# A change to a kernel

A Trainium2 kernel in raw Bass. Each change is traced through the code before it is run; then its result is given, and at the end why.

## The inputs

From the reference program:

~~~python
D_MODEL = 1024
BATCH = 1
SEQ = 256
DEPTH = 2
D_CONF = 512
CONF_KERNEL = 31
D_SHORT = 512
SHORT_KERNEL = 3
D_FF_DENSE = 2816
N_EXPERTS = 8
TOP_K = 2
D_FF_EXPERT = 3584
RMS_EPS = 1e-6
LN_EPS = 1e-5
IN_COLS = 2 * D_CONF + 3 * D_SHORT + 2 * D_MODEL
kernel_name = "hybrid_conformer_shortconv_moe_trunk"
_drawn_inputs = setup_inputs
def setup_inputs(seed: int = 0) -> dict:
    key = jax.random.key(seed)
    keys = iter(jax.random.split(key, 64))
    nrm = lambda shape, scale: jax.random.normal(next(keys), shape, jnp.float32) * scale
    gain = lambda n: 1.0 + nrm((n,), 0.02)
    inp = {"x": nrm((BATCH, SEQ, D_MODEL), 1.0)}
    for l in range(DEPTH):
        p = f"l{l}_"
        inp[p + "norm1"] = gain(D_MODEL)
        inp[p + "w_in"] = nrm((D_MODEL, IN_COLS), D_MODEL ** -0.5)
        inp[p + "conv_a"] = nrm((CONF_KERNEL, D_CONF), CONF_KERNEL ** -0.5)
        inp[p + "conv_a_bias"] = nrm((D_CONF,), 0.02)
        inp[p + "ln_a_g"] = gain(D_CONF)
        inp[p + "ln_a_b"] = nrm((D_CONF,), 0.02)
        inp[p + "w_a"] = nrm((D_CONF, D_MODEL), D_CONF ** -0.5)
        inp[p + "conv_b"] = nrm((SHORT_KERNEL, D_SHORT), SHORT_KERNEL ** -0.5)
        inp[p + "w_b"] = nrm((D_SHORT, D_MODEL), D_SHORT ** -0.5)
        inp[p + "w_o"] = nrm((D_MODEL, D_MODEL), D_MODEL ** -0.5)
        inp[p + "norm2"] = gain(D_MODEL)
        if l % 2 == 0:
            inp[p + "ffn_w1"] = nrm((D_MODEL, D_FF_DENSE), D_MODEL ** -0.5)
            inp[p + "ffn_w3"] = nrm((D_MODEL, D_FF_DENSE), D_MODEL ** -0.5)
            inp[p + "ffn_w2"] = nrm((D_FF_DENSE, D_MODEL), D_FF_DENSE ** -0.5)
        else:
            inp[p + "router"] = nrm((D_MODEL, N_EXPERTS), D_MODEL ** -0.5)
            inp[p + "moe_w1"] = nrm((N_EXPERTS, D_MODEL, D_FF_EXPERT), D_MODEL ** -0.5)
            inp[p + "moe_w3"] = nrm((N_EXPERTS, D_MODEL, D_FF_EXPERT), D_MODEL ** -0.5)
            inp[p + "moe_w2"] = nrm((N_EXPERTS, D_FF_EXPERT, D_MODEL), D_FF_EXPERT ** -0.5)
    inp["final_norm"] = gain(D_MODEL)
    return inp
def setup_inputs(seed=0):
    import zlib
    import numpy as np
    out = dict(_drawn_inputs(seed))
    spreads = {}
    factors = {'l0_ln_a_g': 4.146,
     'l0_ln_a_b': 10.0,
     'l1_conv_a_bias': 4.214,
     'l1_ln_a_g': 13.762,
     'l1_ln_a_b': 64.0,
     'final_norm': 21.239,
     'l0_norm2': 4.213,
     'l1_norm2': 4.19,
     'l1_norm1': 2.965}
    for name, (base, spread) in spreads.items():
        noise = np.random.default_rng([zlib.crc32(name.encode()), seed]).standard_normal(out[name].shape)
        drawn = base * np.exp(spread * noise) if base else spread * noise
        out[name] = __import__('jax').numpy.asarray(drawn.astype(out[name].dtype))
    for name, factor in factors.items():
        out[name] = (out[name] * factor).astype(out[name].dtype)
    return out
~~~

## The kernel

This version passes the check below. Parts that the changes do not touch are left out, as marked.

~~~python
from contextlib import ExitStack
import concourse.bass as bass
from concourse import mybir
F32 = mybir.dt.float32
F32R = mybir.dt.float32r
I32 = mybir.dt.int32
ALU = mybir.AluOpType
ACT = mybir.ActivationFunctionType
AX = mybir.AxisListType
P = 128
BANK = 512
UNIT = 2048
# ... lines 13 to 16 left out
class Unit:
    def __init__(self, fixed, item=0, step=0):
        self.n = item * 42 + step * 6 + fixed
        self.first_round = fixed < SPLIT_SLOTS
        self.first_raw_round = fixed < RAW_SLOTS
        self.raw = fixed % RAW_SLOTS
        self.split = fixed % SPLIT_SLOTS
        self.loads = item * 7 + step + (fixed // RAW_SLOTS + 1)
def trunk(nc, ins, out):
    x_in = ins["x"]
    _, SEQ, D = x_in.shape
    TT = SEQ // P
    KD = D // P
# ... lines 30 to 32 left out
    FD = ins["l0_ffn_w1"].shape[1]
    E, _, FE = ins["l1_moe_w1"].shape
    assert TT == 2 and KD == 8 and NC == 4 and CS == C == BANK and D == 2 * BANK
    MOE_CHUNKS = FE // BANK
    assert MOE_CHUNKS == 7 and FE % BANK == 0
    DENSE_CHUNKS = FD // BANK
    assert FD == DENSE_CHUNKS * BANK + BANK // 2
# ... lines 40 to 43 left out
    U_WA = U_WB + 2
    U_WO = U_WA + 2
    MIX_UNITS = U_WO + 4
    FFN_UNITS = 6 * DENSE_CHUNKS + 3
    LAYER_UNITS = MIX_UNITS + FFN_UNITS
# ... lines 49 to 51 left out
    GDENSE = TT * (DENSE_CHUNKS + 1)
    def rows(w, k):
        return w.rearrange("(k p) n -> p k n", p=P)[:, k[0]:k[1], :]
    def layer_units(l):
        w_in = ins[f"l{l}_w_in"]
        out_ = [rows(w_in, (4 * u, 4 * u + 4))[:, :, c:c + BANK] for c in z_cols for u in range(2)]
        for name, tiles in (("w_b", NC), ("w_a", NC), ("w_o", KD)):
            out_ += [rows(ins[f"l{l}_{name}"], (j, j + 2)) for j in range(0, tiles, 2)]
        return out_
    def dense_units():
        w1, w3, w2 = (ins[f"l0_ffn_{n}"] for n in ("w1", "w3", "w2"))
        out_ = []
        for c in range(DENSE_CHUNKS):
# ... lines 65 to 68 left out
        last = BANK * DENSE_CHUNKS
        out_ += [rows(w, (0, KD))[:, :, last:FD] for w in (w1, w3)]
        out_ += [rows(w2, (4 * DENSE_CHUNKS - 4 + 2 * u, 4 * DENSE_CHUNKS - 2 + 2 * u)) for u in range(2)]
        out_ += [rows(w2, (4 * DENSE_CHUNKS, FD // P))]
# ... lines 73 to 77 left out
    with ExitStack() as ctx:
        def sb(name, shape, dt=F32):
            return ctx.enter_context(nc.sbuf_tensor(name, [P] + shape, dt))
# ... lines 81 to 91 left out
        actT_hi = sb("actT_hi", [KD, SEQ], F32R)
        actT_lo = sb("actT_lo", [KD, SEQ], F32R)
# ... lines 94 to 102 left out
        params = [sb(f"params{l}", [NPAR]) for l in range(2)]
        gain = sb("gain", [D])
        ident = sb("ident", [P])
        mean_of = sb("mean_of", [P])
        ones = sb("ones", [P])
        before = sb("before", [P])
        sumsq = sb("sumsq", [10])
        rstd = sb("rstd", [10])
# ... lines 111 to 118 stand in the diff
        logits = sb("logits", [TT, E])
        pair_gt = sb("pair_gt", [TT, E, E])
        pair_eq = sb("pair_eq", [TT, E, E])
        rank = sb("rank", [TT, E])
        chosen = sb("chosen", [TT, E])
        top = sb("top", [TT])
        prob = sb("prob", [TT, E])
        total = sb("total", [TT])
# ... lines 127 to 142 left out
        ps = ctx.enter_context(nc.psum_tensor("ps", [P, 8, BANK], F32))
# ... lines 144 to 148 left out
        x_landed = [sem(f"x_landed{t}") for t in range(2)]
# ... lines 150 to 190 left out
        x_ready = sem("x_ready")
        dve_step = sem("dve_step")
# ... lines 193 to 197 left out
        router_hi_ready = sem("router_hi_ready")
        router_ready = sem("router_ready")
        logits_done = sem("logits_done")
# ... lines 201 to 204 left out
        items_ready = sem("items_ready")
# ... lines 206 to 221 left out
        RESIDUALS = 3
        scatter_banks = ((2, 3), (5, 7))
        block = ctx.enter_context(nc.Block())
        def moe_unit(kind, i, c, u):
            if kind != "down":
                at = u + (0 if kind == "w1" else 2)
                return Unit(MOE0 + at, i) if isinstance(c, int) and c == 0 else Unit(MOE0 - 2 + at, i, c)
            if isinstance(c, int) and c == MOE_CHUNKS:
                return Unit(MOE0 + 6 * MOE_CHUNKS - 2 + u, i)
            return Unit(MOE0 + 2 + u, i, c)
        def items_of(eng):
            eng.wait_ge(items_ready, 1)
# ... lines 234 to 246 left out
        def load_gain(eng, k):
            if k:
                eng.wait_ge(h_ready, 2 * k)
            eng.dma_start(gain[:, :], norms[k].rearrange("(a d) -> a d", a=1).to_broadcast([P, D])
                          ).then_inc(gain_landed if k else first_gain_landed, 16)
        @block.sync
        def _(eng):
            def load(u, src):
                if not u.first_raw_round:
                    eng.wait_ge(unit_lo, u.n - (RAW_SLOTS - 1))
                k = src.shape[1]
# ... lines 258 to 269 stand in the diff
                        for u in range(2):
                            cols = slice(0, BANK) if isinstance(c, int) else bass.ds(c * BANK, BANK)
                            load(moe_unit(kind, i, c, u), w[e, :, 4 * u:4 * u + 4, cols])
                def down(c):
                    for u in range(2):
                        load(moe_unit("down", i, c, u), moe_down[e, :, bass.ds(4 * (c - 1) + 2 * u, 2), :])
                up(0)
                with eng.Fori(1, MOE_CHUNKS) as c:
# ... lines 278 to 292 left out
        def _(eng):
            step = [0]
            def done(ins_):
                step[0] += 1
                ins_.then_inc(pool_step, 1)
                eng.wait_ge(pool_step, step[0])
# ... lines 299 to 324 left out
            with nc.allow_non_contiguous_dma(reason="the router's rows are eight floats"):
                eng.dma_start(router[:, :, :], ins["l1_router"].rearrange("(k p) e -> p k e", p=P)
                              ).then_inc(router_landed, 16)
            for l in range(2):
                load_gain(eng, 2 * l + 1)
                if l:
                    eng.wait_ge(lnsilu_ready, NC * l)
                for n in range(ACT_TAPS):
                    c = DVE_TILES + n % (NC - DVE_TILES)
                    acc = conv_a[:, c, :]
                    if n < NC - DVE_TILES:
                        eng.wait_ge(tap_ready, ACT_TAPS * l + n + 1)
                        eng.tensor_scalar(acc, tap(n), params[l][:, BIAS + c:BIAS + c + 1], None,
                                          ALU.add).then_inc(tap_added, 1)
                    else:
                        eng.wait_ge(tap_added, ACT_TAPS * l + n + 1 - (NC - DVE_TILES))
                        eng.wait_ge(tap_ready, ACT_TAPS * l + n + 1)
                        eng.tensor_tensor(acc, acc, tap(n), ALU.add).then_inc(tap_added, 1)
                load_gain(eng, 2 * l + 2)
        @block.scalar
        def _(eng):
            def hi(u):
                eng.wait_ge(raw_landed[u.raw], u.loads * 16)
                if not u.first_round:
                    eng.wait_ge(unit_done, u.n - (SPLIT_SLOTS - 1))
                nc.scalar.activation(w_hi[u.split][:, :], raw[u.raw][:, :], ACT.Copy).then_inc(unit_hi, 1)
            def norm(k, t):
                if k == 0:
                    eng.wait_ge(x_landed[t], 16)
                elif k < 4:
                    eng.wait_ge(x_ready, 4 * (k - 1) + 2 * t + 2)
                nc.scalar.activation(h[:, t, :], x[:, t, :], ACT.Square, scale=float(D) ** -0.5,
                                     accum_out=sumsq[:, 2 * k + t:2 * k + t + 1]).then_inc(sumsq_ready, 1)
            def transposed_hi(r, t):
                eng.wait_ge(tT_done, 2 * r + t + 1)
                for b in range(2):
                    nc.scalar.activation(actT_hi[:, 4 * b:4 * b + 4, P * t:P * t + P],
                                         ps[:, 4 + 2 * t + b, :].rearrange("p (k n) -> p k n", k=4),
                                         ACT.Copy).then_inc(tT_hi, 1)
            def norm_block(k, r, m):
                norm(k, 0)
                hi(Unit(m + 1))
                transposed_hi(r, 0)
                norm(k, 1)
                transposed_hi(r, 1)
                hi(Unit(m + 2))
            def chunk_banks(k):
                return 2 * (k % 3)
            def from_z(l, k, func, dst, ready, free=None):
                eng.wait_ge(unit_done, LAYER_UNITS * l + 2 * k + 2)
                if free is not None:
                    eng.wait_ge(*free)
                for t in range(TT):
                    last = nc.scalar.activation(dst(t), ps[:, chunk_banks(k) + t, :], func)
                    if ready is not gate_ready or t == TT - 1:
                        last.then_inc(ready, 1)
            def mixer(l):
                U = LAYER_UNITS * l
                made = [0]
                def taps(count):
                    for n in range(made[0], min(made[0] + count, ACT_TAPS)):
# ... lines 386 to 391 left out
                        nc.scalar.activation(tap(n), convin_a[:, c, k:k + SEQ], ACT.Copy,
                                             scale=params[l][:, k * NC + c:k * NC + c + 1]).then_inc(tap_ready, 1)
                        made[0] = n + 1
                for j in range(3, 6):
                    hi(Unit(U + j))
                from_z(l, A_GATE, ACT.Sigmoid, lambda t: gates[:, t, BANK:2 * BANK], sig_ready,
                       (g_ready, GDENSE) if l else None)
                hi(Unit(U + 6))
                if l == 0:
                    for m in range(2):
                        eng.wait_ge(paramsT_done, m + 1)
                        nc.scalar.activation(params[m][:, :], ps[:, 6 + m, 0:NPAR], ACT.Copy).then_inc(params_ready, 1)
                hi(Unit(U + 7))
                from_z(l, S_C, ACT.Copy, lambda t: gates[:, t, 0:BANK], c_ready)
                for t in range(TT):
# ... lines 407 to 411 left out
                    nc.scalar.activation(convin_a[:, :, KA - 1 + P * t:KA - 1 + P * t + P],
                                         ps[:, 6 + t, :].rearrange("p (c n) -> p c n", c=NC),
                                         ACT.Copy).then_inc(convin_a_ready, 1)
                for j in range(8, 12):
                    hi(Unit(U + j))
                    taps(TAPS_PER_UNIT)
                from_z(l, S_B, ACT.Copy, lambda t: b_tok[:, t, :], b_ready)
                for t in range(TT):
# ... lines 420 to 422 left out
                    nc.scalar.activation(convin_b[:, :, KB - 1 + P * t:KB - 1 + P * t + P],
                                         ps[:, 6 + t, :].rearrange("p (c n) -> p c n", c=NC),
                                         ACT.Copy).then_inc(convin_b_ready, 1)
                for k in range(G0, NZ - 1):
                    for j in range(2):
                        hi(Unit(U + 2 * k + 2 + j))
# ... lines 429 to 434 left out
                nc.scalar.activation(branch_hi[1][:, :, :], conv_b[:, :, :], ACT.Copy).then_inc(branch_hi_ready[1], 1)
                hi(Unit(U + U_WB))
# ... lines 437 to 440 left out
                hi(Unit(U + U_WB + 1))
# ... lines 442 to 446 left out
                hi(Unit(U + U_WA))
# ... lines 448 to 454 left out
                nc.scalar.activation(branch_hi[0][:, :, :].rearrange("p c n -> p (c n)"), act,
                                     ACT.Copy).then_inc(branch_hi_ready[0], 1)
                hi(Unit(U + U_WA + 1))
                hi(Unit(U + U_WO))
                transposed_hi(3 * l + 1, 0)
                hi(Unit(U + U_WO + 1))
                hi(Unit(U + U_WO + 2))
                transposed_hi(3 * l + 1, 1)
                hi(Unit(U + U_WO + 3))
            def chunk_silu(done_n, g, nt, width):
                eng.wait_ge(unit_done, done_n)
                if not (isinstance(g, int) and g == 0):
                    eng.wait_ge(g_ready, g)
                for t in range(nt):
                    nc.scalar.activation(silu[:, t, 0:width], ps[:, 4 + t, 0:width], ACT.Silu).then_inc(silu_ready, 1)
            def gT_high(g, nt, width):
                for t in range(nt):
                    eng.wait_ge(gT_done, g + t + 1)
                    k = width // P
                    nc.scalar.activation(gT_hi[:, 0:k, P * t:P * t + P],
                                         ps[:, 4 + t, 0:width].rearrange("p (k n) -> p k n", k=k),
                                         ACT.Copy).then_inc(gT_hi_ready, 1)
            def dense():
                F = MIX_UNITS
                hi(Unit(F + 3))
                chunk_silu(F + 2, 0, TT, BANK)
                for c in range(1, DENSE_CHUNKS):
                    b = F + 6 * c - 2
                    for j in range(4):
                        hi(Unit(b + j))
                    chunk_silu(b + 2, TT * c, TT, BANK)
                    hi(Unit(b + 4))
                    gT_high(TT * (c - 1), TT, BANK)
                    hi(Unit(b + 5))
                b = F + 6 * DENSE_CHUNKS - 2
                hi(Unit(b))
                hi(Unit(b + 1))
                chunk_silu(b + 1, TT * DENSE_CHUNKS, TT, BANK // 2)
                hi(Unit(b + 2))
                gT_high(TT * (DENSE_CHUNKS - 1), TT, BANK)
                hi(Unit(b + 3))
# ... lines 496 to 509 stand in the diff
            hi(Unit(LAYER_UNITS))
            norm_block(2, 3, LAYER_UNITS)
            mixer(1)
            hi(Unit(MOE0))
            norm_block(3, 5, MOE0)
            eng.wait_ge(shifted_ready, 1)
            nc.scalar.activation(prob[:, :, :], logits[:, :, :], ACT.Exp).then_inc(exp_ready, 1)
            def up(i, c, skip=0):
                units = [moe_unit(kind, i, c, u) for kind in ("w1", "w3") for u in range(2)]
                for u in units[skip:]:
                    hi(u)
                chunk_silu(units[1].n + 1, i * MOE_CHUNKS + (c + GDENSE), 1, BANK)
            def gathered_hi(i):
                for b in range(2):
                    eng.wait_ge(gather_done, i * 2 + b + 1)
                    nc.scalar.activation(actT_hi[:, 4 * b:4 * b + 4, 0:P],
                                         ps[:, 2 + b, :].rearrange("p (k n) -> p k n", k=4),
                                         ACT.Copy).then_inc(hsel_hi_ready, 1)
            def copy_y(i):
                eng.wait_ge(unit_done, moe_unit("down", i, MOE_CHUNKS, 1).n + 1)
                for b in range(2):
                    nc.scalar.activation(y_sb[:, b, :], ps[:, b, :], ACT.Copy).then_inc(y_copied, 1)
# ... lines 532 to 534 left out
            def body(i, following):
                def chunk(c):
                    up(i, c)
                    hi(moe_unit("down", i, c, 0))
                    gT_high(i * MOE_CHUNKS + (c + (GDENSE - 1)), 1, BANK)
                    hi(moe_unit("down", i, c, 1))
                chunk(1)
                eng.wait_ge(selT_done, i + 1)
                nc.scalar.activation(selT[:, :], ps[:, 5, 0:SEQ], ACT.Copy).then_inc(selT_ready, 1)
                with eng.Fori(2, MOE_CHUNKS) as c:
                    chunk(c)
                hi(moe_unit("down", i, MOE_CHUNKS, 0))
                gT_high(i * MOE_CHUNKS + (MOE_CHUNKS + GDENSE - 1), 1, BANK)
                if following is None:
                    hi(moe_unit("down", i, MOE_CHUNKS, 1))
                    copy_y(i)
                else:
                    j = following()[0]
                    hi(moe_unit("down", i, MOE_CHUNKS, 1))
                    gathered_hi(j)
                    for u in range(2):
                        hi(moe_unit("w1", j, 0, u))
# ... lines 557 to 564 stand in the diff
            step = [0]
            def done(ins_):
                step[0] += 1
                ins_.then_inc(dve_step, 1)
                eng.wait_ge(dve_step, step[0])
            def lo(u):
                eng.wait_ge(raw_landed[u.raw], u.loads * 16)
                eng.wait_ge(unit_hi, u.n + 1)
                nc.vector.tensor_tensor(w_lo[u.split][:, :], raw[u.raw][:, :], w_hi[u.split][:, :],
                                        ALU.subtract).then_inc(unit_lo, 1)
            def norm(k, t):
                s = 2 * k + t
                eng.wait_ge(sumsq_ready, s + 1)
                a, y, w = (m[:, s:s + 1] for m in (sumsq, rstd, newton))
                done(nc.vector.tensor_scalar(a, a, RMS_EPS, 0.5, ALU.add, ALU.mult))
                done(nc.vector.tensor_scalar(y.bitcast(I32), a.bitcast(I32), -0.5, float(0x5F3759DF - (1 << 22)),
                                             ALU.mult, ALU.add))
                for n in range(3):
                    done(nc.vector.scalar_tensor_tensor(out=w, in0=y, scalar=a, in1=y, op0=ALU.mult, op1=ALU.mult))
                    if n < 2:
                        done(nc.vector.scalar_tensor_tensor(out=y, in0=w, scalar=-1.5, in1=y, op0=ALU.add, op1=ALU.mult))
                done(nc.vector.tensor_scalar(w, w, -1.0, 1.5, ALU.mult, ALU.add))
                done(nc.vector.tensor_tensor(y, y, w, ALU.mult))
                eng.wait_ge(*((gain_landed, 16 * k) if k else (first_gain_landed, 16)))
                nc.vector.scalar_tensor_tensor(out=h[:, t, :], in0=x[:, t, :], scalar=rstd[:, s:s + 1],
                                               in1=gain[:, :], op0=ALU.mult, op1=ALU.mult).then_inc(h_ready, 1)
            def residual(q, t, end):
# ... lines 592 to 595 left out
                for b in range(2):
                    part = x[:, t, BANK * b:BANK * (b + 1)]
                    nc.vector.tensor_tensor(part, part, ps[:, 2 * t + b, :], ALU.add).then_inc(x_ready, 1)
            def transposed_lo(r, t):
                for b in range(2):
                    eng.wait_ge(tT_hi, 4 * r + 2 * t + b + 1)
                    part = slice(4 * b, 4 * b + 4), slice(P * t, P * t + P)
                    nc.vector.tensor_tensor(actT_lo[:, part[0], part[1]],
                                            ps[:, 4 + 2 * t + b, :].rearrange("p (k n) -> p k n", k=4),
                                            actT_hi[:, part[0], part[1]], ALU.subtract).then_inc(tT_lo, 1)
            def norm_block(k, r, m):
                residual(k - 1, 0, m)
                norm(k, 0)
                residual(k - 1, 1, m)
                transposed_lo(r, 0)
                norm(k, 1)
                lo(Unit(m + 1))
                transposed_lo(r, 1)
                lo(Unit(m + 2))
            def mixer(l):
                U = LAYER_UNITS * l
                par = params[l]
                def product(k, dst, tmp, tmp_ready, ready):
                    eng.wait_ge(unit_done, U + 2 * k + 2)
# ... lines 620 to 625 left out
                def conv_taps(n):
                    for _ in range(min(n, len(taps))):
# ... lines 628 to 635 left out
                        if k == 0:
                            ins_ = nc.vector.tensor_scalar(conv_a[:, c, :], src, w, par[:, BIAS + c:BIAS + c + 1],
                                                           ALU.mult, ALU.add)
                        else:
                            ins_ = nc.vector.scalar_tensor_tensor(out=conv_a[:, c, :], in0=src, scalar=w,
                                                                  in1=conv_a[:, c, :], op0=ALU.mult, op1=ALU.add)
# ... lines 642 to 644 left out
                for j in range(3, 6):
                    lo(Unit(U + j))
                product(A_VAL, a_tok, gates[:, :, BANK:2 * BANK], sig_ready, a_ready)
                for j in range(6, 9):
                    lo(Unit(U + j))
                conv_taps(8)
                lo(Unit(U + 9))
                product(S_X, v_tok, gates[:, :, 0:BANK], c_ready, v_ready)
                conv_taps(6)
                for j in range(10, U_WB):
                    lo(Unit(U + j))
                    conv_taps(6 if j < 14 else 10)
                    if j == 14:
                        eng.wait_ge(convin_b_ready, TT * (l + 1))
                        for k in range(KB):
                            for c in range(NC):
# ... lines 661 to 664 left out
                                else:
                                    eng.wait_ge(conv_b_dve, NC * (KB * l + k - 1) + c + 1)
                                    ins_ = nc.vector.scalar_tensor_tensor(out=conv_b[:, c, :], in0=src, scalar=w,
                                                                          in1=conv_b[:, c, :], op0=ALU.mult, op1=ALU.add)
# ... lines 669 to 676 left out
                lo(Unit(U + U_WB))
# ... lines 678 to 685 left out
                lo(Unit(U + U_WB + 1))
# ... lines 687 to 692 left out
                lo(Unit(U + U_WA))
                eng.wait_ge(branch_hi_ready[0], l + 1)
                nc.vector.tensor_tensor(branch_lo[0][:, :, :].rearrange("p c n -> p (c n)"),
                                        v_tok[:, :, :].rearrange("p t n -> p (t n)"),
                                        branch_hi[0][:, :, :].rearrange("p c n -> p (c n)"),
                                        ALU.subtract).then_inc(branch_lo_ready[0], 1)
                lo(Unit(U + U_WA + 1))
                eng.wait_ge(unit_done, U + U_WA)
                eng.wait_ge(gate_ready, 4 * (l + 1))
                for t in range(TT):
# ... lines 703 to 709 stand in the diff
                    else:
                        eng.wait_ge(unit_done, U + U_WO)
                    for b in range(2):
                        ga = gates[:, t, BANK * b:BANK * (b + 1)]
# ... lines 714 to 719 stand in the diff
                transposed_lo(3 * l + 1, 1)
                lo(Unit(U + U_WO + 3))
            def chunk_g(done_n, g, nt, width):
                eng.wait_ge(unit_done, done_n)
                for t in range(nt):
                    eng.wait_ge(silu_ready, g + t + 1)
                    nc.vector.tensor_tensor(g_tok[:, t, 0:width], ps[:, 6 + t, 0:width], silu[:, t, 0:width],
                                            ALU.mult).then_inc(g_ready, 1)
            def gT_low(g, nt, width):
                k = width // P
                for t in range(nt):
                    eng.wait_ge(gT_hi_ready, g + t + 1)
                    nc.vector.tensor_tensor(gT_lo[:, 0:k, P * t:P * t + P],
                                            ps[:, 4 + t, 0:width].rearrange("p (k n) -> p k n", k=k),
# ... lines 734 to 744 stand in the diff
                    chunk_g(b + 4, TT * c, TT, BANK)
                b = F + 6 * DENSE_CHUNKS - 2
                for j in range(3):
                    lo(Unit(b + j))
                gT_low(TT * (DENSE_CHUNKS - 1), TT, BANK)
                lo(Unit(b + 3))
                chunk_g(b + 2, TT * DENSE_CHUNKS, TT, BANK // 2)
                lo(Unit(b + 4))
# ... lines 753 to 763 stand in the diff
                    done(v.tensor_tensor(pair_gt[:, t], pair_gt[:, t], pair_eq[:, t], ALU.add))
                    done(v.tensor_reduce(rank[:, t, :], pair_gt[:, t], AX.X, ALU.add))
                v.tensor_scalar(chosen[:, :, :], rank[:, :, :], 1.5, None, ALU.is_lt).then_inc(chosen_ready, 1)
                done(v.tensor_reduce(top[:, :], logits[:, :, :], AX.X, ALU.max))
                v.tensor_tensor(logits[:, :, :], logits[:, :, :],
                                top[:, :].rearrange("p (t a) -> p t a", a=1).to_broadcast([P, TT, E]),
                                ALU.subtract).then_inc(shifted_ready, 1)
                eng.wait_ge(chosen_ready, 1)
                eng.wait_ge(exp_ready, 1)
                done(v.tensor_tensor(prob[:, :, :], prob[:, :, :], chosen[:, :, :], ALU.mult))
                done(v.tensor_reduce(total[:, :], prob[:, :, :], AX.X, ALU.add))
                done(v.reciprocal(total[:, :], total[:, :]))
                done(v.tensor_tensor(route[:, :, TT:2 * TT].rearrange("p e t -> p t e"), prob[:, :, :],
                                     total[:, :].rearrange("p (t a) -> p t a", a=1).to_broadcast([P, TT, E]), ALU.mult))
                eng.wait_ge(count_done, 1)
                counts = ps[:, 5, :]
# ... lines 780 to 785 stand in the diff
                done(v.tensor_reduce(over_before[:, :], over_pairs[:, :, :], AX.X, ALU.add))
                done(v.tensor_tensor(over_index[:, :], over[:, :], iota_e[:, :], ALU.mult))
                done(v.tensor_tensor(over_pairs[:, :, :],
                                     iota_e[:, :].rearrange("p (e a) -> p e a", a=1).to_broadcast([P, E, E]),
                                     over_before[:, :].rearrange("p (a j) -> p a j", a=1).to_broadcast([P, E, E]),
                                     ALU.is_equal))
                done(v.tensor_tensor(over_pairs[:, :, :], over_pairs[:, :, :],
                                     over_index[:, :].rearrange("p (a j) -> p a j", a=1).to_broadcast([P, E, E]), ALU.mult))
                done(v.tensor_reduce(items_f[:, 1 + E:1 + 2 * E], over_pairs[:, :, :], AX.X, ALU.add))
                done(v.tensor_copy(items_f[:, 1:1 + E], iota_e[:, :]))
                done(v.tensor_reduce(items_f[:, 0:1], over[:, :], AX.X, ALU.add))
                done(v.tensor_scalar(items_f[:, 0:1], items_f[:, 0:1], float(E), None, ALU.add))
                v.tensor_copy(items[:, :], items_f[:, :]).then_inc(items_ready, 1)
            def select(i, e, group, read_by=None):
                if i is not e:
                    e = eng.value_load(items[0:1, bass.ds(i + 1, 1)], min_val=0, max_val=E - 1)
                if read_by is not None:
# ... lines 803 to 806 left out
                if read_by is not None:
# ... lines 808 to 817 left out
            def add_back(i, t):
                eng.wait_ge(cur_ready, i * 2 + 2)
                for b in range(2):
                    eng.wait_ge(scatter_done, i * 4 + 2 * t + b + 1)
                    part = x[:, t, BANK * b:BANK * (b + 1)]
                    nc.vector.scalar_tensor_tensor(out=part, in0=ps[:, scatter_banks[t][b], :],
                                                   scalar=cur_weight[:, t:t + 1], in1=part,
                                                   op0=ALU.mult, op1=ALU.add).then_inc(x_ready, 1)
            def up(i, c, skip=0, last=4):
                units = [moe_unit(kind, i, c, u) for kind in ("w1", "w3") for u in range(2)]
                for u in units[skip:last]:
                    lo(u)
# ... lines 830 to 835 stand in the diff
                for u in range(2):
                    lo(moe_unit("w1", i, 1, u))
                chunk_g(n, i * MOE_CHUNKS + GDENSE, 1, BANK)
            def body(i, following):
                def chunk(c, ahead=0):
                    n = up(i, c, ahead)
                    lo(moe_unit("down", i, c, 0))
                    gT_low(i * MOE_CHUNKS + (c + (GDENSE - 1)), 1, BANK)
                    lo(moe_unit("down", i, c, 1))
                    chunk_g(n, i * MOE_CHUNKS + (c + GDENSE), 1, BANK)
                chunk(1, 2)
                eng.wait_ge(x_ready, i * 4 + 4 * RESIDUALS)
                nc.vector.tensor_copy(cur_weight[:, :], cur[:, TT:2 * TT]).then_inc(cur_ready, 1)
                if following is not None:
# ... lines 850 to 852 left out
                lo(moe_unit("down", i, MOE_CHUNKS, 0))
                gT_low(i * MOE_CHUNKS + (MOE_CHUNKS + GDENSE - 1), 1, BANK)
                if following is None:
                    lo(moe_unit("down", i, MOE_CHUNKS, 1))
                    for t in range(TT):
                        add_back(i, t)
                else:
                    j = following()[0]
                    lo(moe_unit("down", i, MOE_CHUNKS, 1))
                    gathered_lo(j)
                    up(j, 0, 0, 3)
                    add_back(i, 0)
# ... lines 865 to 880 stand in the diff
            dense()
            lo(Unit(LAYER_UNITS))
            norm_block(2, 3, LAYER_UNITS)
            mixer(1)
            lo(Unit(MOE0))
            norm_block(3, 5, MOE0)
            routing()
            for_items(eng, start, body, 3)
            for t in range(TT):
                norm(4, t)
        @block.tensor
        def _(eng):
            mm = nc.tensor.matmul
            def product(dst, act, w, start, stop):
                (act_hi, act_lo), (wh, wl) = act, w
                mm(dst, act_hi, wh, start=start, stop=False)
                mm(dst, act_hi, wl, start=False, stop=False)
                return mm(dst, act_lo, wh, start=False, stop=stop)
# ... lines 899 to 904 left out
            def up_by_tile(n, r, bank):
                transposes(r, 0, h_ready, norm_of(r) * TT + 1)
                for t in range(TT):
                    for j in range(2):
                        u = Unit(n + j)
                        if j == 0:
                            eng.wait_ge(tT_lo, 4 * r + 2 * t + 2)
                        eng.wait_ge(unit_lo, u.n + 1)
                        for q in range(4):
                            last = product(ps[:, bank + t, :], stationary(act, 4 * j + q, t),
                                           weights(u, BANK * q, BANK * (q + 1)),
                                           start=(j == 0 and q == 0), stop=(j == 1 and q == 3))
                        if t == TT - 1:
# ... lines 918 to 927 stand in the diff
                                       start=(j == 0 and q == 0), stop=(k * j + q == KD - 1))
                last.then_inc(unit_done, 1)
            def norm_of(r):
                return {0: 0, 2: 1, 3: 2, 5: 3}[r]
            def transposes(r, t, ready, value):
                eng.wait_ge(ready, value)
                for k in range(KD):
                    last = nc.tensor.transpose(ps[:, 4 + 2 * t + k // 4, P * (k % 4):P * (k % 4) + P],
# ... lines 936 to 943 left out
            def mixer(l):
                U = LAYER_UNITS * l
                def z(k):
                    for j in range(2):
                        up_unit(Unit(U + 2 * k + j), j, 2 * (k % 3), TT)
                up_by_tile(U, 3 * l, 0)
# ... lines 950 to 971 left out
                up_unit(Unit(U + 2 * NZ - 2), 0, 2 * ((NZ - 1) % 3), TT)
# ... lines 973 to 975 left out
                for c in range(NC):
                    last = mm(ps[:, 6, 0:SEQ], mean_of[:, :], conv_a[:, c, :], start=(c == 0), stop=(c == NC - 1))
                last.then_inc(mean_done, 1)
                up_unit(Unit(U + 2 * NZ - 1), 1, 2 * ((NZ - 1) % 3), TT)
                eng.wait_ge(squares_ready, l + 1)
                for c in range(NC):
                    last = mm(ps[:, 7, 0:SEQ], mean_of[:, :],
# ... lines 983 to 988 left out
                for j in range(2):
                    u = Unit(U + U_WB + j)
# ... lines 991 to 1001 left out
                for t in range(TT):
                    for j in range(2):
                        if t and j:
                            transposes(3 * l + 1, 0, merged_ready, TT * l + 1)
                        last = down_tile(U + U_WA + j, branch[0], 2 * j, t, 4, j == 0, j == 1)
# ... lines 1007 to 1011 left out
                for t, j in ((0, 0), (0, 1), (0, 2), (1, 0), (1, 1), (0, 3), (1, 2), (1, 3)):
# ... lines 1013 to 1016 left out
                    last = down_tile(U + U_WO + j, act, 2 * j, t, 0, j == 0, j == 3)
# ... lines 1018 to 1021 left out
            def down_tile(n, left, k0, t, bank, first, final):
                u = Unit(n)
                eng.wait_ge(unit_lo, n + 1)
                for q in range(2):
                    for b in range(2):
                        last = product(ps[:, bank + 2 * t + b, :], stationary(left, k0 + q, t),
# ... lines 1028 to 1030 left out
            def g_transposes(g, nt, width, silu_count):
                if silu_count is not None:
                    eng.wait_ge(silu_ready, silu_count)
                for t in range(nt):
                    eng.wait_ge(g_ready, g + t + 1)
                    for k in range(width // P):
                        last = nc.tensor.transpose(ps[:, 4 + t, P * k:P * k + P], g_tok[:, t, P * k:P * k + P], ident[:, :])
                    last.then_inc(gT_done, 1)
            def dense():
                F = MIX_UNITS
                up_by_tile(F, 2, 4)
                for j in range(2):
                    up_unit(Unit(F + 2 + j), j, 6, TT)
                for c in range(1, DENSE_CHUNKS):
                    b = F + 6 * c - 2
                    for j in range(2):
                        up_unit(Unit(b + j), j, 4, TT)
                    eng.wait_ge(g_ready, TT * c)
                    up_unit(Unit(b + 2), 0, 6, TT)
                    g_transposes(TT * (c - 1), TT, BANK, TT * (c + 1))
                    up_unit(Unit(b + 3), 1, 6, TT)
                    eng.wait_ge(gT_lo_ready, TT * c)
                    dense_down(b + 4, c == 1, False)
# ... lines 1054 to 1061 stand in the diff
                for t in range(TT):
                    last = down_tile(b + 3, gT, 2, t, 0, False, False)
                    if t:
                        last.then_inc(unit_done, 1)
                    eng.wait_ge(gT_lo_ready, TT * DENSE_CHUNKS + t + 1)
                    down_tile(b + 4, gT, 0, t, 0, False, True).then_inc(unit_done if t else res_tile0_done, 1)
            def dense_down(n, first, final, count=2):
                for j in range(count):
                    u = Unit(n + j)
# ... lines 1071 to 1074 left out
                                last = product(ps[:, 2 * t + b, :], stationary(gT, 2 * j + q, t),
                                               weights(u, D * q + BANK * b, D * q + BANK * (b + 1)),
                                               start=first and j == 0 and q == 0, stop=final)
                    last.then_inc(unit_done, 1)
            def routing():
                transposes(5, 0, h_ready, 3 * TT + 1)
                eng.wait_ge(router_ready, 1)
                for t in range(TT):
# ... lines 1083 to 1091 stand in the diff
                eng.wait_ge(chosen_ready, 1)
                counts = ps[:, 5, :]
                mm(counts[:, 0:E], before[:, :], chosen[:, 0, :], start=True, stop=True)
                mm(counts[:, E:2 * E], ones[:, :], chosen[:, 0, :], start=True, stop=False)
                mm(counts[:, E:2 * E], before[:, :], chosen[:, 1, :], start=False, stop=True)
                mm(counts[:, 2 * E:3 * E], ones[:, :], chosen[:, 0, :], start=True, stop=False)
                mm(counts[:, 2 * E:3 * E], ones[:, :], chosen[:, 1, :], start=False, stop=True).then_inc(count_done, 1)
            def gather(i, b):
                if b == 0:
                    eng.wait_ge(sel_ready, i * TT + TT)
                for k in range(4 * b, 4 * b + 4):
                    for t in range(TT):
                        last = mm(ps[:, 2 + b, P * (k % 4):P * (k % 4) + P], h[:, t, P * k:P * k + P], sel[:, t, :],
# ... lines 1105 to 1120 left out
            def up_w1(i, c):
                for j in range(2):
                    up_unit(moe_unit("w1", i, c, j), j, 4, 1)
            def up_w3(i, c):
                eng.wait_ge(g_ready, g_of(i, c))
                up_unit(moe_unit("w3", i, c, 0), 0, 6, 1)
                if not isinstance(c, int) or c:
                    g_transposes(g_of(i, c) - 1, 1, BANK, g_of(i, c) + 1)
                up_unit(moe_unit("w3", i, c, 1), 1, 6, 1)
            def scatter(i):
                eng.wait_ge(selT_ready, i + 1)
                for t in range(TT):
                    for b in range(2):
                        if t == 0:
                            eng.wait_ge(y_copied, i * 2 + b + 1)
                        mm(ps[:, scatter_banks[t][b], :], selT[:, P * t:P * t + P], y_sb[:, b, :],
                           start=True, stop=True).then_inc(scatter_done, 1)
            def start(i, prepared):
                gather(i, 0)
                gather(i, 1)
# ... lines 1141 to 1146 stand in the diff
                eng.wait_ge(x_ready, i * 4 + 4 * RESIDUALS)
                for t in range(TT):
                    last = nc.tensor.transpose(ps[:, 5, P * t:P * t + P], sel[:, t, :], ident[:, :])
                last.then_inc(selT_done, 1)
                down(i, 1, True)
                with eng.Fori(2, MOE_CHUNKS) as c:
                    up_w1(i, c)
                    up_w3(i, c)
                    down(i, c, False)
                if following is None:
                    g_transposes(g_of(i, MOE_CHUNKS - 1), 1, BANK, None)
                    down(i, MOE_CHUNKS, False, True)
                    scatter(i)
                else:
                    j = following()[0]
                    g_transposes(g_of(i, MOE_CHUNKS - 1), 1, BANK, None)
# ... lines 1163 to 1190 left out
~~~

## The check

Each version is built for the chip and then run in the instruction-level simulator with its race detector on. The run must end, and the outputs must be finite and agree with the reference within bounds. A version can fail by a data race, a semaphore race, a deadlock, NaN or inf, wrong values, a read of memory that it has not written, or a refusal by the build. The simulator fills memory that was never written with NaN and refuses most reads of bytes that still belong to an earlier tile.

## Change 1, to the kernel above

~~~diff
--- before.py
+++ after.py
@@ -111,8 +111,7 @@
         newton = sb("newton", [10])
         ln_eps = sb("ln_eps", [1])
         router = sb("router", [KD, E])
-        router_hi = sb("router_hi", [KD, E], F32R)
-        router_lo = sb("router_lo", [KD, E], F32R)
+        router_parts = sb("router_parts", [KD, 2, E], F32R)
         earlier = sb("earlier", [E, E])
         iota_e = sb("iota_e", [E])
         iota_s = sb("iota_s", [SEQ])
@@ -258,12 +257,12 @@
                 dst = raw[u.raw][:, 0:k * src.shape[2]].rearrange("p (k n) -> p k n", k=k)
                 eng.dma_start(dst, src).then_inc(raw_landed[u.raw], 16)
             x_rows = x_in.rearrange("b (t p) d -> p (b t) d", p=P)
-            for t in range(TT):
-                eng.dma_start(x[:, t, :], x_rows[:, t, :]).then_inc(x_landed[t], 16)
-                if t == 0:
-                    load_gain(eng, 0)
+            eng.dma_start(x[:, 0, :], x_rows[:, 0, :]).then_inc(x_landed[0], 16)
+            load_gain(eng, 0)
             for n, src in enumerate(static_units):
                 load(Unit(n), src)
+                if n == 0:
+                    eng.dma_start(x[:, 1, :], x_rows[:, 1, :]).then_inc(x_landed[1], 16)
             def item(i, e):
                 def up(c):
                     for w, kind in zip(moe_up, ("w1", "w3")):
@@ -496,14 +495,15 @@
                 hi(Unit(b + 4))
                 gT_high(TT * DENSE_CHUNKS, TT, BANK // 2)
             norm(0, 0)
+            hi(Unit(0))
+            transposed_hi(0, 0)
             norm(0, 1)
-            hi(Unit(0))
-            for t in range(TT):
-                transposed_hi(0, t)
-                hi(Unit(t + 1))
+            hi(Unit(1))
+            transposed_hi(0, 1)
+            hi(Unit(2))
             mixer(0)
             eng.wait_ge(router_landed, 16)
-            nc.scalar.activation(router_hi[:, :, :], router[:, :, :], ACT.Copy).then_inc(router_hi_ready, 1)
+            nc.scalar.activation(router_parts[:, :, 0, :], router[:, :, :], ACT.Copy).then_inc(router_hi_ready, 1)
             hi(Unit(MIX_UNITS))
             norm_block(1, 2, MIX_UNITS)
             dense()
@@ -557,8 +557,8 @@
                     copy_y(i)
                     up(j, 0, 2)
             n = for_items(eng, start, body, 3)
-            eng.wait_ge(x_ready, n * 4 + 4 * RESIDUALS)
             for t in range(TT):
+                eng.wait_ge(x_ready, n * 4 + (4 * RESIDUALS - 2 * (TT - 1 - t)))
                 norm(4, t)
         @block.vector
         def _(eng):
@@ -703,7 +703,6 @@
                     for b in range(2):
                         done(nc.vector.tensor_tensor(h[:, t, BANK * b:BANK * (b + 1)], ps[:, 2 * t + b, :],
                                                      gates[:, t, D + BANK * b:D + BANK * (b + 1)], ALU.mult))
-                lo(Unit(U + U_WO))
                 for t in range(TT):
                     if t == 0:
                         eng.wait_ge(ya_tile0_done, l + 1)
@@ -714,6 +713,7 @@
                         done(nc.vector.tensor_tensor(ga, ps[:, 4 + 2 * t + b, :], ga, ALU.mult))
                     nc.vector.tensor_tensor(h[:, t, :], h[:, t, :], gates[:, t, 0:D], ALU.add).then_inc(merged_ready, 1)
                     if t == 0:
+                        lo(Unit(U + U_WO))
                         transposed_lo(3 * l + 1, 0)
                         lo(Unit(U + U_WO + 1))
                 lo(Unit(U + U_WO + 2))
@@ -734,11 +734,12 @@
                                             gT_hi[:, 0:k, P * t:P * t + P], ALU.subtract).then_inc(gT_lo_ready, 1)
             def dense():
                 F = MIX_UNITS
-                lo(Unit(F + 3))
+                for j in range(3, 6):
+                    lo(Unit(F + j))
                 chunk_g(F + 4, 0, TT, BANK)
                 for c in range(1, DENSE_CHUNKS):
                     b = F + 6 * c - 2
-                    for j in range(5):
+                    for j in range(2 if c == 1 else 0, 5):
                         lo(Unit(b + j))
                     gT_low(TT * (c - 1), TT, BANK)
                     lo(Unit(b + 5))
@@ -753,11 +754,13 @@
                 gT_low(TT * DENSE_CHUNKS, TT, BANK // 2)
             def routing():
                 v = nc.vector
-                eng.wait_ge(logits_done, TT)
-                done(v.tensor_copy(logits[:, :, :], ps[:, 4, 0:TT * E].rearrange("p (t e) -> p t e", t=TT)))
                 one = logits[:, :, :].rearrange("p t (e a) -> p t e a", a=1).to_broadcast([P, TT, E, E])
                 other = logits[:, :, :].rearrange("p t (a j) -> p t a j", a=1).to_broadcast([P, TT, E, E])
                 for t in range(TT):
+                    eng.wait_ge(logits_done, t + 1)
+                    parts = ps[:, 4 + t, 0:2 * E]
+                    done(v.tensor_copy(logits[:, t, :], parts[:, E:2 * E]))
+                    done(v.tensor_tensor(logits[:, t, :], parts[:, 0:E], logits[:, t, :], ALU.add))
                     done(v.tensor_tensor(pair_gt[:, t], other[:, t], one[:, t], ALU.is_gt))
                     done(v.tensor_tensor(pair_eq[:, t], other[:, t], one[:, t], ALU.is_equal))
                     done(v.tensor_tensor(pair_eq[:, t], pair_eq[:, t], earlier[:, :, :], ALU.mult))
@@ -780,6 +783,9 @@
                 done(v.scalar_tensor_tensor(out=place[:, :, :], in0=counts[:, 0:TT * E].rearrange("p (t e) -> p t e", t=TT),
                                             scalar=1.0, in1=chosen[:, :, :], op0=ALU.add, op1=ALU.mult))
                 done(v.tensor_scalar(route[:, :, 0:TT].rearrange("p e t -> p t e"), place[:, :, :], -1.0, None, ALU.add))
+            def overflow():
+                v = nc.vector
+                counts = ps[:, 5, :]
                 done(v.tensor_scalar(over[:, :], counts[:, TT * E:TT * E + E], float(P) + 0.5, None, ALU.is_gt))
                 over_j = over[:, :].rearrange("p (a j) -> p a j", a=1).to_broadcast([P, E, E])
                 done(v.tensor_tensor(over_pairs[:, :, :], over_j, earlier[:, :, :], ALU.mult))
@@ -830,6 +836,8 @@
                 return units[3].n + 1
             def start(i, prepared):
                 select(i, i if isinstance(i, int) else None, 0 if isinstance(i, int) else 1)
+                if isinstance(i, int):
+                    overflow()
                 gathered_lo(i)
                 first_g(i, up(i, 0, prepared))
             def first_g(i, n):
@@ -865,16 +873,17 @@
                     n = up(j, 0, 3)
                     add_back(i, 1)
                     first_g(j, n)
-            for t in range(TT):
-                norm(0, t)
+            norm(0, 0)
             lo(Unit(0))
-            for t in range(TT):
-                transposed_lo(0, t)
-                lo(Unit(t + 1))
+            transposed_lo(0, 0)
+            norm(0, 1)
+            lo(Unit(1))
+            transposed_lo(0, 1)
+            lo(Unit(2))
             mixer(0)
             eng.wait_ge(router_landed, 16)
             eng.wait_ge(router_hi_ready, 1)
-            nc.vector.tensor_tensor(router_lo[:, :, :], router[:, :, :], router_hi[:, :, :],
+            nc.vector.tensor_tensor(router_parts[:, :, 1, :], router[:, :, :], router_parts[:, :, 0, :],
                                     ALU.subtract).then_inc(router_ready, 1)
             lo(Unit(MIX_UNITS))
             norm_block(1, 2, MIX_UNITS)
@@ -918,10 +927,12 @@
                             last.then_inc(unit_done, 1)
                         elif j == 0:
                             transposes(r, 1, h_ready, norm_of(r) * TT + 2)
-            def up_unit(u, j, bank, nt, width=BANK):
+            def up_unit(u, j, bank, nt, width=BANK, halfway=None):
                 eng.wait_ge(unit_lo, u.n + 1)
                 k = UNIT // width
                 for q in range(k):
+                    if halfway is not None and q == k // 2:
+                        halfway()
                     for t in range(nt):
                         last = product(ps[:, bank + t, 0:width], stationary(act, k * j + q, t),
                                        weights(u, width * q, width * (q + 1)),
@@ -1054,8 +1065,8 @@
                 b = F + 6 * DENSE_CHUNKS - 2
                 up_unit(Unit(b), 0, 4, TT, BANK // 2)
                 eng.wait_ge(g_ready, TT * DENSE_CHUNKS)
-                up_unit(Unit(b + 1), 0, 6, TT, BANK // 2)
-                g_transposes(TT * (DENSE_CHUNKS - 1), TT, BANK, TT * (DENSE_CHUNKS + 1))
+                up_unit(Unit(b + 1), 0, 6, TT, BANK // 2,
+                        lambda: g_transposes(TT * (DENSE_CHUNKS - 1), TT, BANK, TT * (DENSE_CHUNKS + 1)))
                 eng.wait_ge(gT_lo_ready, TT * DENSE_CHUNKS)
                 dense_down(b + 2, False, False, 1)
                 g_transposes(TT * DENSE_CHUNKS, TT, BANK // 2, None)
@@ -1083,9 +1094,9 @@
                     eng.wait_ge(tT_lo, 4 * 5 + 2 * t + 2)
                     for k in range(KD):
                         for a, left in enumerate((actT_hi, actT_lo)):
-                            for b, right in enumerate((router_hi, router_lo)):
-                                last = mm(ps[:, 4, E * t:E * t + E], left[:, k, P * t:P * t + P], right[:, k, :],
-                                          start=(k == a == b == 0), stop=(k == KD - 1 and a == b == 1))
+                            last = mm(ps[:, 4 + t, 0:2 * E], left[:, k, P * t:P * t + P],
+                                      router_parts[:, k, :, :].rearrange("p a e -> p (a e)"),
+                                      start=(k == a == 0), stop=(k == KD - 1 and a == 1))
                     last.then_inc(logits_done, 1)
                     if t == 0:
                         transposes(5, 1, h_ready, 3 * TT + 2)
@@ -1141,6 +1152,8 @@
                 eng.wait_ge(hsel_lo_ready, i * 2 + 2)
                 up_w1(i, 0)
                 up_w3(i, 0)
+                if isinstance(i, int):
+                    eng.wait_ge(items_ready, 1)
             def body(i, following):
                 up_w1(i, 1)
                 up_w3(i, 1)
~~~

### Trace

1. Hunks in order.
 - `router_hi`/`router_lo` become `router_parts` [KD,2,E] F32R.
 - Sync: x tile 1 is loaded after unit 0 (`x_landed[1]`).
 - Scalar prologue is interleaved by tile; the router copy goes to `[:, :, 0, :]`.
 - Scalar end: one `x_ready` wait per tile.
 - Vector mixer: `lo(U_WO)` moves behind the first `merged_ready`.
 - Vector dense: `lo(F+4)` and `lo(F+5)` move ahead of `chunk_g`.
 - Vector routing: logits come from banks 4 and 5, 16 columns each.
 - `overflow()` is split off and called in `start`.
 - Vector prologue is interleaved; the router low part goes to `[:, :, 1, :]`.
 - `up_unit` gains `halfway`; the dense tail puts `g_transposes` inside unit b+1.
 - Router matmuls are 16 wide into bank 4+t.
 - PE `start` waits on `items_ready`.

2. Router storage. Old size: 2 × 8 × 8 × 4 = 512 bytes; new size: 8 × 2 × 8 × 4 = 512 bytes. Scalar writes half 0 and increments `router_hi_ready`; Vector waits on it, writes half 1 and increments `router_ready`; PE waits on that before its first read. Both halves are written under the new name. The moving operand `router_parts[:, k, :, :]` flattens to 16 contiguous floats on 128 partitions, which is legal.

3. Loads. Sync issues x0, gain, unit 0, x1, unit 1 and so on. Unit 0 is in the first raw round, so `load` does not wait and x1 cannot be held up. Each x tile has its own semaphore, read by `norm(0, t)`.

4. Prologue, three engines.
 - Scalar: norm 0, hi 0, thi 0, norm 1, hi 1, thi 1, hi 2.
 - Vector: norm 0, lo 0, tlo 0, norm 1, lo 1, tlo 1, lo 2.
 - PE `up_by_tile(0,0,0)`: transposes 0 (`h_ready` 1), `tT_lo` 2, `unit_lo` 1, products, transposes 1 (`h_ready` 2), `unit_lo` 2.

 Can these form a cycle? thi 0 needs `tT_done` 1, which among these three engines needs only `h_ready` 1. norm 1 needs `sumsq_ready` 2, from Scalar after thi 0. thi 1 needs `tT_done` 2, which needs unit 0 split and `h_ready` 2; both come earlier on Vector. `unit_lo` 2 comes from lo 1, before tlo 1. No cycle. `sumsq_ready` still counts 1, 2 in tile order.

5. Final norm. The total is 12 + 4n. The last item's `add_back(i, 0)` brings it to 12 + 4(n-1) + 2 = 4n + 10, exactly the t=0 wait (12 - 2); t=1 waits 4n + 12. All increments come from Vector in order, so a count names one pair of writes. The Square also overwrites `h[:, 0, :]`. Could a gather still read it? The last item's gather was consumed by Scalar through `gather_done` before its chunks, so the reads are over. Vector writes h only after `sumsq_ready` 9.

6. Mixer. `lo(U_WO)` now follows `merged_ready` for t=0. That merge needs `ya_tile0_done` (units U_WA and U_WA+1, both already split by Vector). PE's `transposes(3l+1, 0, merged_ready, ...)` stands before tile (1,1) of w_a and needs no U_WO. `hi(U_WO)` waits for units well before U_WA+1's completion, for any slot count of at least 2. For t=1 `unit_done` U+U_WO needs only w_a units plus the transposes. Nothing on that path asks for `lo(U_WO)` earlier.

7. Dense start, b = F+4 for c=1. New order: lo F+3, F+4, F+5, `chunk_g`, then j=2..4 gives F+6, F+7, F+8, then F+9. Every unit appears once. Suspicion: PE writes banks 4 and 5 for unit F+4 after only `unit_lo`, and `chunk_g`, which waited on `silu_ready`, used to stand in front of that lo. Does Silu still finish reading first? Scalar runs `chunk_silu(F+2, ...)` before `hi(Unit(b))`, and `lo(F+4)` waits on `unit_hi`. The Trainium skill's TensorE page gives ACT as strict FIFO and its PSUM page says engine-attached increments fire on completion, so `unit_hi` F+5 follows the Silu reads. Banks 6 and 7 stay guarded by `eng.wait_ge(g_ready, TT * c)`.
 Deadlock there? `hi(F+5)` needs `unit_done` no higher than F+4, which requires `lo(F+3)`, already issued. It proceeds.

8. Halfway. Width 256 gives k=8, so the transposes run before q=4. Accumulation is in banks 6 and 7, transposes in 4 and 5, so a transpose clearing its own bank's bits harms no open group. They wait for `silu_ready` TT*(DENSE_CHUNKS+1); Scalar's `chunk_silu(b + 1, ...)` needs only unit b, done before. Could `chunk_g(b + 2, ...)` overwrite `g_tok` under the transposes? Vector's `gT_low` precedes it and follows `gT_done`; the transposes have finished.

9. Router matmuls. For t=0 the group starts at k=a=0 in bank 4, ends at k=7, a=1: columns 0:8 hold products with the high part, 8:16 with the low part. `transposes(5, 1)` writes banks 6 and 7. For t=1 bank 5 is used; its transposed data was read before `tT_lo` 22, which PE awaited. Vector copies columns 8:16, then adds 0:8 with a single PSUM input, `done` between them. The sum has the same four terms as before. `ps[:, 5]` is reused for counts after `chosen_ready`, which follows both bank 5 reads.

10. Overflow. It reads `counts[:, TT*E:TT*E+E]` in bank 5, now after `select`. Next PE writes: gather banks 2 and 3, up banks 4 and 6, g transposes bank 4; bank 5 next in `body`'s `sel` transposes. The added `eng.wait_ge(items_ready, 1)` closes that, since the increment is on the last overflow instruction. All names used (`over`, `iota_e`, `items_f`, `v`, `counts` among them) are defined. Vector reaches it without `gathered_lo`, so engines waiting on `items_ready` early are still released, provided `select` itself does not wait for them.

11. Could Vector wait for its own `items_ready`? `items_of` begins with that wait, and the body of `for_items` is left out. `select` with `i is e` skips the items load for the integer item, so the first start is independent of items. The printed lines show no Vector wait on it ahead of `start`; this remains the open place. Repeated integer starts would run `overflow()` again and raise a counter awaited only at 1; whether there are any is not printed.

12. Weighing: no printed line gives a fault. The riskiest new access is the late read of bank 5 in `overflow`, closed by `eng.wait_ge(items_ready, 1)` in PE's `start`; second is the Silu read of banks 4 and 5, closed by the FIFO order of `hi(F+4)`. The residual risk is a self-wait in the unprinted item loop. The forecast is a pass.

Verdict before the run: it passes the check (chance of passing: 83 in 100).

### Result

The version passed the check.

## Why change 1 passed

A near version failed with a data race:

~~~text
PsumBankConflict: PSUM bank conflict (core 0): DVE READ(ps) and the earlier PE WRITE(ps) both use PSUM bank 4, partitions 0-31, and nothing orders them: the earlier instruction is PE instruction #2328 and engine DVE is only synchronized with PE instructions through #2312.
Prior Instruction I-6293 :  PE Matmult out=[dt.float32@ps_set+2064:[[4096, 128], [1, 16]]] in=[dt.float32r@router_parts_set+112:[[128, 128], [1, 16]], dt.float32r@actT_lo_set+1920:[[2048, 128], [1, 128]]] start_tensor_calc=False stop_tensor_calc=True tile_size=(128, 128) tile_position=(0, 0)  update:S[logits_done]++1
[cut]
~~~

From that version to this one:

~~~diff
--- before.py
+++ after.py
@@ -558,6 +558,6 @@
                     up(j, 0, 2)
             n = for_items(eng, start, body, 3)
-            eng.wait_ge(x_ready, n * 4 + 4 * RESIDUALS)
             for t in range(TT):
+                eng.wait_ge(x_ready, n * 4 + (4 * RESIDUALS - 2 * (TT - 1 - t)))
                 norm(4, t)
         @block.vector
@@ -759,5 +759,5 @@
                 for t in range(TT):
                     eng.wait_ge(logits_done, t + 1)
-                    parts = ps[:, 4, 2 * E * t:2 * E * (t + 1)]
+                    parts = ps[:, 4 + t, 0:2 * E]
                     done(v.tensor_copy(logits[:, t, :], parts[:, E:2 * E]))
                     done(v.tensor_tensor(logits[:, t, :], parts[:, 0:E], logits[:, t, :], ALU.add))
@@ -1095,5 +1095,5 @@
                     for k in range(KD):
                         for a, left in enumerate((actT_hi, actT_lo)):
-                            last = mm(ps[:, 4, 2 * E * t:2 * E * (t + 1)], left[:, k, P * t:P * t + P],
+                            last = mm(ps[:, 4 + t, 0:2 * E], left[:, k, P * t:P * t + P],
                                       router_parts[:, k, :, :].rearrange("p a e -> p (a e)"),
                                       start=(k == a == 0), stop=(k == KD - 1 and a == 1))
~~~

The place most easily broken is the logits handoff. The old code read bank 4 only after `eng.wait_ge(logits_done, TT)`, when both tiles' matmuls were over. Now Vector reads tile 0 after `eng.wait_ge(logits_done, t + 1)`, while PE may already run tile 1.

The near version put both tiles in `ps[:, 4, 2 * E * t:2 * E * (t + 1)]`. Its message names a PE write at 2064, which is 4 × 512 + 16: bank 4, column 16, tile 1. The operand offsets agree: `router_parts_set+112` is k = 7, and `actT_lo_set+1920` is 7 × 256 + 128. DVE is synchronized through #2312, and #2328 is 16 matmuls later, exactly one tile's 8 × 2. The columns are disjoint, but the PSUM skill page states that two engines on one bank and quadrant collide whatever the address; the message applies the same rule.

Here `ps[:, 4 + t, 0:2 * E]`, in both the matmul and the read, puts tile 1 in bank 5. Transposes for tile 1 go to banks 6 and 7, so nothing PE writes meanwhile touches bank 4. Bank 5's earlier transposed data was consumed before the `tT_lo` wait of 22, and the counts reuse bank 5 only after `chosen_ready`.

The trace in hindsight. The forecast was right. One sentence of step 8 is false: `chunk_silu(b + 1, TT * DENSE_CHUNKS, TT, BANK // 2)` does not need only unit b, because it also waits for `g_ready` at TT * DENSE_CHUNKS. The step's conclusion stands, since PE itself waits for that count in `eng.wait_ge(g_ready, TT * DENSE_CHUNKS)` before unit b+1. The other steps hold. Step 9 carries the decisive facts: bank 4 for tile 0, bank 5 for tile 1, transposes in 6 and 7, and bank 5 free after `tT_lo` 22. It never asked, however, whether Vector's read of tile 0, released by one `logits_done`, overlaps PE's tile 1 matmuls; the near version's run shows that this was the main risk. Step 12 ranked the late read of bank 5 in `overflow` highest instead. Step 11 rested on the left-out `for_items`, and step 6 on the unprinted increment of `ya_tile0_done`; the pass settles both doubts for the simulator. A chip run is not run.

To carry over. When one wait for all tiles is split into a wait per tile, check that the producer's next tile goes to a different PSUM bank or quadrant from the one being read, or that the producer waits for that read first; without such a wait, disjoint columns of one bank and quadrant are not enough.
